# A change to a kernel

A Trainium2 kernel in Tile for eight cores. Each change is traced through the code before it is run; then its result is given, and at the end why.

## The inputs

From the reference program:

~~~python
D_MODEL = 2048
BATCH = 1
SEQ = 256
DEPTH = 2
N_A_LAYERS = DEPTH // 2
N_B_LAYERS = DEPTH - N_A_LAYERS
EPS = 1e-6
GLA_HEADS = 4
GLA_KEY_DIM = D_MODEL // 2
GLA_VAL_DIM = D_MODEL
GLA_HEAD_K = GLA_KEY_DIM // GLA_HEADS
GLA_HEAD_V = GLA_VAL_DIM // GLA_HEADS
GLA_GATE_RANK = 16
GLA_GATE_NORMALIZER = 16.0
GLA_CHUNK = 64
MOBA_HEADS = 16
MOBA_HEAD_DIM = D_MODEL // MOBA_HEADS
MOBA_BLOCK = 256
MOBA_TOPK = 3
MOBA_Q_CHUNK = 32
REL_BUCKETS = 32
REL_MAX_DISTANCE = 128
FFN_HIDDEN = ((8 * D_MODEL // 3 + 255) // 256) * 256
CONV_WIDTH = 3
kernel_name = "yoco_gla_moba_convffn_t5bias"
_drawn_inputs = setup_float32
def setup_float32(seed: int = 0) -> dict:
    key = jax.random.key(0)
    ks = jax.random.split(key, 21)
    f32 = jnp.float32
    def nrm(k, shape, scale):
        return jax.random.normal(k, shape, f32) * scale
    def gain(k, shape):
        return 1.0 + 0.02 * jax.random.normal(k, shape, f32)
    D, KD, VD, R = D_MODEL, GLA_KEY_DIM, GLA_VAL_DIM, GLA_GATE_RANK
    HD = MOBA_HEADS * MOBA_HEAD_DIM
    F = FFN_HIDDEN
    return {
        "x": nrm(ks[0], (BATCH, SEQ, D), 1.0),
        "gla_norm": gain(ks[1], (N_A_LAYERS, D)),
        "gla_w_in": nrm(ks[2], (N_A_LAYERS, D, 2 * KD + 2 * VD), D ** -0.5),
        "gla_gk_w1": nrm(ks[3], (N_A_LAYERS, D, R), D ** -0.5),
        "gla_gk_w2": nrm(ks[4], (N_A_LAYERS, R, KD), R ** -0.5),
        "gla_gk_b": nrm(ks[5], (N_A_LAYERS, KD), 0.1),
        "gla_o_norm": gain(ks[6], (N_A_LAYERS, GLA_HEAD_V)),
        "gla_w_out": nrm(ks[7], (N_A_LAYERS, VD, D), VD ** -0.5),
        "kv_norm": gain(ks[8], (D,)),
        "kv_w": nrm(ks[9], (D, 2 * HD), D ** -0.5),
        "k_norm_w": gain(ks[10], (MOBA_HEAD_DIM,)),
        "moba_norm": gain(ks[11], (N_B_LAYERS, D)),
        "moba_w_q": nrm(ks[12], (N_B_LAYERS, D, HD), D ** -0.5),
        "moba_q_norm": gain(ks[13], (N_B_LAYERS, MOBA_HEAD_DIM)),
        "moba_w_out": nrm(ks[14], (N_B_LAYERS, HD, D), HD ** -0.5),
        "rel_bias": nrm(ks[15], (REL_BUCKETS, MOBA_HEADS), 0.2),
        "ffn_norm": gain(ks[16], (DEPTH, D)),
        "ffn_w_up": nrm(ks[17], (DEPTH, D, 2 * F), D ** -0.5),
        "ffn_conv_w": nrm(ks[18], (DEPTH, CONV_WIDTH, 2 * F), CONV_WIDTH ** -0.5),
        "ffn_conv_b": nrm(ks[19], (DEPTH, 2 * F), 0.02),
        "ffn_w_down": nrm(ks[20], (DEPTH, F, D), F ** -0.5),
    }
def setup_float32(seed=0):
    import zlib
    import numpy as np
    out = dict(_drawn_inputs(seed))
    spreads = {}
    factors = {'gla_o_norm': 4.389,
     'kv_norm': 8.0,
     'k_norm_w': 8.0,
     'moba_norm': 8.0,
     'moba_q_norm': 8.0,
     'ffn_norm': 3.051,
     'ffn_conv_b': 3.02,
     'rel_bias': 3.101}
    for name, (base, spread) in spreads.items():
        noise = np.random.default_rng([zlib.crc32(name.encode()), seed]).standard_normal(out[name].shape)
        drawn = base * np.exp(spread * noise) if base else spread * noise
        out[name] = __import__('jax').numpy.asarray(drawn.astype(out[name].dtype))
    for name, factor in factors.items():
        out[name] = (out[name] * factor).astype(out[name].dtype)
    return out
def setup_inputs():
    return {k: jnp.asarray(v).astype(jnp.bfloat16) for k, v in setup_float32(0).items()}
~~~

## The kernel

This version passes the check below. Parts that the changes do not touch are left out, as marked.

~~~python
import math
import ml_dtypes
import numpy as np
import concourse.bass as bass
from concourse import mybir
ACT = mybir.ActivationFunctionType
ALU = mybir.AluOpType
AX = mybir.AxisListType
BF = mybir.dt.bfloat16
F32 = mybir.dt.float32
HF = mybir.dt.float16
G8 = [list(range(8))]
C8 = ("core_a", "core_b", "hbm")
EPS = 1e-6
H = 128
FH = 704
def input_shard_spec():
    return {
        "gla_gk_w2": (None, None, ("core_a", "core_b")),
        "gla_gk_b": (None, ("core_a", "core_b")),
        "gla_o_norm": (None, "hbm"),
        "gla_w_out": (None, None, C8),
# ... lines 23 to 43 left out
def kernel(tc, ins, outs):
    nc = tc.nc
    out = outs[0]
    mm = nc.tensor.matmul
    V, S, P = nc.vector, nc.scalar, nc.gpsimd
# ... lines 49 to 54 left out
    with ExitStack() as st:
        cst = st.enter_context(tc.sbuf_pool(name="cst", bufs=1))
        wp = st.enter_context(tc.sbuf_pool(name="wp", bufs=1))
        wk = st.enter_context(tc.sbuf_pool(name="wk", bufs=2))
        rcv = st.enter_context(tc.sbuf_pool(name="rcv", bufs=1))
        ps = st.enter_context(tc.psum_pool(name="ps", bufs=1))
        drp = st.enter_context(tc.tile_pool(name="drp", bufs=1, space=bass.MemoryType.DRAM))
        st.enter_context(tc.manual_schedule())
        oall = [rcv.tile([128, 8, 2, H], HF, name=f"oall{i}") for i in range(2)]
        hall = [rcv.tile([128, 8, 2, H], HF, name=f"hall{i}") for i in range(2)]
        o5 = [rcv.tile([128, 8, 2, H], HF, name=f"o5{i}") for i in range(2)]
        hid1 = [rcv.tile([128, 8, 3, H], HF, name=f"hid1{i}") for i in range(2)]
        hid2 = [rcv.tile([128, 8, 3, H], HF, name=f"hid2{i}") for i in range(2)]
        fin = [o5[i][:].bitcast(BF).rearrange("p c m t -> p c (m t)") for i in range(2)]
        dnr = [hid1[i][:].rearrange("p c j t -> p (c j t)")[:, 0:2048].rearrange("p (c f) -> p c f", c=8) for i in range(2)]
        dns = [hid2[i][:].rearrange("p c j t -> p (c j t)")[:, 0:2048].rearrange("p (c f) -> p c f", c=8) for i in range(2)]
        ssr = [rcv.tile([128, 8, 1], F32, name=f"ssr{i}") for i in range(8)]
        idf = cst.tile([128, 128], F32, name="idf")
        P.memset(idf[:], 1.0)
        P.affine_select(out=idf[:], in_=idf[:], pattern=[[1, 128]], compare_op=ALU.is_equal, fill=0.0, base=0, channel_multiplier=-1)
        idb = cst.tile([128, 128], BF, name="idb")
        V.tensor_copy(idb[:], idf[:])
        idh = cst.tile([128, 128], HF, name="idh")
        V.tensor_copy(idh[:], idf[:])
        x = ins["x"]
        xb = wp.tile([128, 5, 2048], BF, name="xb", tag="wd")
        xt = [xb[:, i, :] for i in range(2)]
        xw = [xb[:, 2 + i, :].bitcast(HF).rearrange("p (j t) -> p j t", j=16) for i in range(2)]
        for i in range(2):
            nc.scalar.dma_start(out=xt[i], in_=x[0, i * H:(i + 1) * H, :])
        pid = nc.sync.partition_id()
        head = nc.sync.snap(pid // 2)
        gnorm = cst.tile([128, 16], BF, name="gnorm")
        nc.scalar.dma_start(out=gnorm[:], in_=ins["gla_norm"][0, :].rearrange("(p j) -> p j", p=128))
        w1 = cst.tile([128, 16, 16], BF, name="w1")
        nc.scalar.dma_start(out=w1[:], in_=ins["gla_gk_w1"][0, :, :].rearrange("(p j) r -> p j r", p=128))
        w2 = cst.tile([17, 256], BF, name="w2")
        nc.scalar.dma_start(out=w2[0:16, :], in_=ins["gla_gk_w2"][0, :, :])
        nc.scalar.dma_start(out=w2[16:17, :], in_=ins["gla_gk_b"][0:1, :])
        warm = cst.tile([1, 1], F32, name="warm")
        V.memset(warm[:], 0.0)
        S.activation(warm[:], warm[:], ACT.Exp)
        shared = [t[:] for t in (*oall, *hall, *o5, *hid1, *hid2, *ssr)]
        cc = st.enter_context(tc.collective(replica_groups=G8, shared_outs=shared, sems=30))
        sems = list(cc.sems)
        def bcast(dst, src, a2a=False):
            s = sems.pop(0)
            if a2a:
                n = cc.remote_dma_broadcast_einops(dst, src, remote_sem=s, rearrange="R p S f -> S p R f")
            else:
                n = cc.remote_dma_broadcast_einops(dst, src, remote_sem=s, repeat="R p f -> S p R f")
            cc.wait_inc(s, n, acquire=[dst])
        def w8(nm):
            return wp.tile([128, 16, 256], BF, name=nm, tag="w8", bufs=5)
        wi = ins["gla_w_in"]
        def load_in(nm, off):
            t = w8(nm)
            nc.sync.dma_start(out=t[:], in_=wi[0, :, bass.ds(off, 256)].rearrange("(p j) c -> p j c", p=128))
            return t
        wv = wp.tile([128, 16, 272], BF, name="wv", tag="up01")
# ... lines 115 to 118 left out
        vec = cst.tile([12, 128], BF, name="vec")
        relb = cst.tile([33, 2], BF, name="relb")
        V.memset(relb[:], 1.0)
        oht = cst.tile([33, 384], BF, name="oht")
        pmask = cst.tile([128, 8], F32, name="pmask")
        nc.sync.dma_start(out=pmask[:], in_=pm_d[bass.ds(pid, 1), :].partition_broadcast(128))
        xs = cst.tile([128, 2, 256], BF, name="xs")
        nc.sync.dma_start(out=xs[:], in_=x[0, :, bass.ds(pid * 256, 256)].rearrange("(i p) c -> p i c", p=128))
        cvw = cst.tile([16, FH], BF, name="cvw")
# ... lines 128 to 131 left out
        def gate(d, g):
            if g is not None:
                tc.add_manual_dep(d.ins, g.ins.name, mybir.DependencyInfo(mybir.DependencyClass.Sync, mybir.DependencyReason.DATA), reason="pace")
        def load_w8(nm, src, g=None):
            t = w8(nm)
            d = nc.sync.dma_start(out=t[:], in_=src.rearrange("(k p) c -> p k c", p=128))
            gate(d, g)
            return t
        CW = (384, 320)
        def up_tiles(L):
            return {(au, ci): wp.tile([128, 16, 384 if (au, ci) != (1, 1) else 320], BF, name=f"up{L}{au}{ci}", tag=f"up{au}{ci}")
                    for ci in range(2) for au in range(2)}
        def up_piece(L, up, n, g=None):
            ci, au, kh = n // 4, (n // 2) % 2, n % 2
            w = CW[ci]
            src = ins["ffn_w_up"][L, kh * 1024:(kh + 1) * 1024, bass.ds(pid * FH + (au * 8 * FH + ci * 384), w)]
            d = nc.sync.dma_start(out=up[au, ci][:, kh * 8:(kh + 1) * 8, 0:w], in_=src.rearrange("(k p) c -> p k c", p=128))
            gate(d, g)
        def load_down(L, g=None):
            if L == 0:
                t = wp.tile([128, 5, 2048], BF, name="wd0", tag="wd")
                th = th0
                wsrc = ins["ffn_w_down"]
                for j in range(5):
                    d = nc.sync.dma_start(out=t[:, j, :], in_=wsrc[0, bass.ds(pid * FH + j * 128, 128), :])
                    gate(d, g)
                nc.sync.dma_start(out=th[64:128, :], in_=wsrc[0, bass.ds(pid * FH + 640, 64), :])
                return t, th
            t = wp.tile([128, 8, 5, 256], BF, name=f"wd{L}", tag="wd")
            th = wp.tile([128, 8, 256], BF, name=f"wdh{L}", tag="wdh")
            cs = bass.ds(pid * 256, 256)
            for c in range(8):
                d = nc.sync.dma_start(out=t[:, c, :, :], in_=ins["ffn_w_down"][L, c * FH:c * FH + 640, cs].rearrange("(j p) n -> p j n", p=128))
                gate(d, g)
            d = nc.sync.dma_start(out=th[64:128, :, :], in_=ins["ffn_w_down"][L, :, cs].rearrange("(c r) n -> r c n", r=FH)[640:704, :, :])
            return t, th
        onf = cst.tile([128, 128], F32, name="onf")
        V.memset(onf[:], 1.0)
        onb = cst.tile([128, 128], BF, name="onb")
        V.memset(onb[:], 1.0)
        nhalf = cst.tile([128, 1], F32, name="nhalf")
        V.memset(nhalf[:], -0.5)
        th0 = wp.tile([128, 2048], BF, name="wdh0", tag="wdh")
        V.memset(th0[0:64, :], 0.0)
        smask = cst.tile([128, 4, 64], F32, name="smask")
# ... lines 177 to 179 left out
        for i in range(2):
            t = cst.tile([17, 128], HF, name=f"tsb{i}")
            V.memset(t[:], 1.0)
            tsb.append(t)
        def mmt(shape, dt=F32, nm="mm"):
            return ps.tile(shape, dt, name=nm, tag="mm", bufs=5)
        def smt(shape, dt=F32, nm="sm"):
            return ps.tile(shape, dt, name=nm, tag="sm", bufs=3)
        def bc2(ap, n):
            return ap.unsqueeze(1).to_broadcast([128, n, ap.shape[-1]])
        def bcast_col(col, nm):
            dg = wk.tile([128, 128], F32, name="dg", tag="dg")
            V.tensor_scalar(dg[:], idf[:], col, None, ALU.mult)
            p = smt([128, 128], nm="bcp")
            mm(p[:], onf[:], dg[:], start=True, stop=True)
            return p
        h = cst.tile([128, 2, 256], F32, name="h")
        rtok = []
        for i in range(2):
            ss = wk.tile([128, 1], F32, name="xss")
            S.activation(xb[:, 4, :], xt[i], ACT.Square, accum_out=ss[:])
            for b in range(2):
                pt = ps.tile([128, 8, 128], BF, name="ptr", tag="mm", bufs=5)
                xv = xt[i].rearrange("t (p j) -> t p j", j=16)
                for j in range(8):
                    nc.tensor.transpose(pt[:, j, :], xv[:, :, b * 8 + j], idb[:])
                V.tensor_tensor(xw[i][:, b * 8:(b + 1) * 8, :], pt[:], gnorm[:, b * 8:(b + 1) * 8].unsqueeze(2).to_broadcast([128, 8, 128]), ALU.mult)
            ms = wk.tile([128, 1], F32, name="xms")
            P.tensor_scalar(ms[:], ss[:], 1.0 / 2048, EPS, ALU.mult, ALU.add)
            rs = cst.tile([128, 1], F32, name=f"xrs{i}")
            P.tensor_tensor(rs[:], ms[:], nhalf[:], ALU.pow)
            rtok.append(rs)
        V.tensor_copy(wv[:, :, 256:272], w1[:])
        for r0, r1, ap in ((0, 2, ins["gla_o_norm"][0, :]), (6, 8, ins["ffn_norm"][0, :]), (2, 4, ins["kv_norm"][:]),
                           (4, 6, ins["moba_norm"][0, :]), (8, 10, ins["ffn_norm"][1, :]), (10, 11, ins["k_norm_w"][:]),
                           (11, 12, ins["moba_q_norm"][0, :])):
            P.dma_start(out=vec[r0:r1, :], in_=ap.rearrange("(m p) -> m p", p=128))
        P.dma_start(out=relb[0:32, :], in_=ins["rel_bias"][:, :])
        P.dma_start(out=oht[:], in_=oh_d[:, :])
        vt = []
        tkt = []
        for i in range(2):
# ... lines 222 to 224 left out
            v = cst.tile([128, 256], HF, name=f"vt{i}", tag=f"gv{i}")
            S.activation(v[:], p[:, 0:256], ACT.Copy, scale=rtok[i][:])
            vt.append(v)
            t = wk.tile([128, 16], HF, name="tkt")
            V.tensor_scalar(t[:], p[:, 256:272], rtok[i][:], None, ALU.mult)
            tkt.append(t)
        for i in range(2):
            pt = smt([16, 128], HF, nm="tps")
            nc.tensor.transpose(pt[:], tkt[i][:], idh[:])
            V.tensor_copy(tsb[i][0:16, :], pt[:])
        def proj_T(w, i, nm, mid=None):
            p = mmt([128, 2, 128], nm=nm)
            for m in range(2):
                for j in range(16):
                    mm(p[:, m, :], w[:, j, m * 128:(m + 1) * 128], xw[i][:, j, :], start=(j == 0), stop=(j == 15))
                if mid is not None and m == 0:
                    mid()
            return p
        gke = []
        pgs = []
        def gk_start():
            for i in range(2):
                pg = smt([128, 2, 128], nm="gkp")
                for m in range(2):
                    mm(pg[:, m, :], w2[:, m * 128:(m + 1) * 128], tsb[i][:], start=True, stop=True)
                e = wk.tile([128, 256], F32, name="gke", tag="s0")
                pgf = pg[:].rearrange("p m t -> p (m t)")
                S.activation(e[:], pgf, ACT.Abs)
                S.activation(e[:], e[:], ACT.Exp, scale=-1.0)
                gke.append(e)
                pgs.append(pgf)
        pqs = [proj_T(wq, 0, "pq", gk_start)]
        rbc = []
        for i in range(2):
            bp = bcast_col(rtok[i][:], "rb")
            rb = cst.tile([128, 128], F32, name=f"rbc{i}", tag=f"gr{i}")
# ... lines 261 to 266 left out
        for i in range(2):
            ls = wk.tile([128, 256], F32, name="gkls", tag="s1")
            V.scalar_tensor_tensor(ls[:], pgs[i], 0.0, gke[i][:], ALU.min, ALU.subtract)
            b = wk.tile([128, 4, 64], F32, name="gkb", tag="s2")
            V.tensor_tensor_scan(b[:].rearrange("p c t -> p (c t)"), smask[:].rearrange("p c t -> p (c t)"), ls[:], 0.0, ALU.mult, ALU.add)
            d = wk.tile([128, 4, 64], F32, name="gkd", tag="s3")
            V.tensor_tensor(d[:], b[:, :, 63:64].to_broadcast([128, 4, 64]), b[:], ALU.subtract)
            eb = wk.tile([128, 2, 128], F32, name=f"eb{i}", tag="s5")
            S.activation(eb[:].rearrange("p m (c t) -> p (m c) t", c=2), b[:], ACT.Exp, scale=1.0 / 16)
            en = wk.tile([128, 2, 128], F32, name=f"en{i}", tag="s6")
            S.activation(en[:].rearrange("p m (c t) -> p (m c) t", c=2), b[:], ACT.Exp, scale=-1.0 / 16)
            ee = wk.tile([128, 2, 128], F32, name=f"ee{i}", tag="s7")
            S.activation(ee[:].rearrange("p m (c t) -> p (m c) t", c=2), d[:], ACT.Exp, scale=1.0 / 16)
            dc = cst.tile([128, 2, 2], F32, name=f"dc{i}")
# ... lines 281 to 290 left out
        KE = cst.tile([128, 2, 128], F32, name="KE", tag="g0")
        QX = cst.tile([128, 2, 128], F32, name="QX", tag="g1")
        for i in range(2):
            pq = pqs[i]
            q = cst.tile([128, 2, 128], F32, name=f"qd{i}")
# ... lines 296 to 300 left out
        for i in range(2):
            pk = proj_T(wkk, i, "pk")
            ka = cst.tile([128, 2, 128], F32, name=f"KA{i}", tag=f"ga{i}")
            kb = cst.tile([128, 2, 128], F32, name=f"KB{i}")
# ... lines 305 to 313 left out
        vecs = cst.tile([128, 12], F32, name="vecs")
        qnw = cst.tile([128, 1], F32, name="qnw")
        onw = cst.tile([128, 2], F32, name="onw")
        def small_vecs():
            pvv = smt([128, 12], BF, nm="pvec")
            nc.tensor.transpose(pvv[:], vec[:], idb[0:12, 0:12])
            V.tensor_copy(vecs[:], pvv[:])
            V.tensor_scalar(qnw[:], vecs[:, 11:12], 128.0 ** -0.5, None, ALU.mult)
            V.tensor_scalar(onw[:], vecs[:, 0:2], 0.5, None, ALU.mult)
            for i in range(2):
                pxs = smt([128, 2, 128], BF, nm="pxs")
                for m in range(2):
                    nc.tensor.transpose(pxs[:, m, :], xs[:, i, m * 128:(m + 1) * 128], idb[:])
                V.tensor_copy(h[:, :, i * H:(i + 1) * H], pxs[:])
        bias = cst.tile([128, 2, 256], BF, name="bias")
        skew = cst.tile([128, 2, 384], BF, name="skew", tag="ga0")
        def build_bias():
            rbl = cst.tile([33, 2, 128], BF, name="rbl")
            V.tensor_copy(rbl[:], relb[:].unsqueeze(2).to_broadcast([33, 2, 128]))
            for hd in range(2):
                pb = smt([128, 384], nm="pb")
                mm(pb[:], rbl[:, hd, :], oht[:], start=True, stop=True)
                V.tensor_copy(skew[:, hd, :], pb[:])
        def load_bias():
            scr = drp.tile([2, 128 * 384], BF, name="scr")
            nc.sync.dma_start(out=scr[:, :].rearrange("h (q j) -> q h j", j=384), in_=skew[:])
            nc.sync.dma_start(out=bias[:], in_=scr[:, 127:127 + 128 * 383].rearrange("h (q j) -> q h j", j=383)[:, :, 0:256])
        def gla_scores(i):
# ... lines 342 to 346 left out
            a = cst.tile([128, 128], HF, name=f"att{i}")
# ... lines 348 to 350 left out
            if i == 1:
                for j in range(2):
                    mm(p[:, 1, :], KE[:, j, :], QX[:, j, :], start=(j == 0), stop=(j == 1))
                ax = cst.tile([128, 128], HF, name="attx")
                S.copy(ax[:], p[:, 1, :])
            return a, ax
        def gla_out(i, a, ax):
            p = mmt([128, 2, 128], nm="pO")
            for m in range(2):
                if i == 1:
                    mm(p[:, m, :], vt[0][:, m * 128:(m + 1) * 128], ax[:], start=True, stop=False)
                mm(p[:, m, :], vt[i][:, m * 128:(m + 1) * 128], a[:], start=(i == 0), stop=True)
            sq = wk.tile([128, 2, 128], BF, name="osq", tag="s3")
            S.activation(sq[:], p[:], ACT.Square)
            return p, sq
        def col_sum(sq, nm):
            p = smt([128, 1], nm="cs")
            for m in range(2):
                mm(p[:], sq[:, m, :], onb[:, 0:1], start=(m == 0), stop=(m == 1))
            r = wk.tile([128, 1], F32, name="csr")
            d = V.tensor_copy(r[:], p[:])
            return r, d
        ssi = [0]
        def send_ss(rd):
            r, _ = rd
            t = ssr[ssi[0]]
            ssi[0] += 1
            bcast(t[:], r[:])
            return t
        def proj_g(pgt, i, m):
            for j in range(16):
                mm(pgt[:, m, :], wg[:, j, m * 128:(m + 1) * 128], xw[i][:, j, :], start=(j == 0), stop=(j == 15))
        def gla_gate(pgt, p, i):
            g = wk.tile([128, 2, 128], F32, name="gg", tag="s0")
            V.tensor_tensor(g[:], pgt[:], bc2(rbc[i][:], 2), ALU.mult)
            e = wk.tile([128, 2, 128], F32, name="ge", tag="s1")
            S.activation(e[:], g[:], ACT.Tanh, scale=0.5)
            V.scalar_tensor_tensor(e[:], e[:], 1.0, g[:], ALU.add, ALU.mult)
            o = wk.tile([128, 2, 128], F32, name="og", tag="s4")
            for m in range(2):
                V.scalar_tensor_tensor(o[:, m, :], e[:, m, :], onw[:, m:m + 1], p[:, m, :], ALU.mult, ALU.mult)
            return o
        def gla_rstd(sr):
            tmp = wk.tile([128, 8], F32, name="ptmp")
            V.tensor_tensor(tmp[:], sr[:].rearrange("p r o -> p (r o)"), pmask[:], ALU.mult)
            s1 = wk.tile([128, 1], F32, name="ps1")
            V.reduce_sum(s1[:], tmp[:], AX.X)
            V.tensor_scalar(s1[:], s1[:], 1.0 / 512, EPS, ALU.mult, ALU.add)
            P.tensor_tensor(s1[:], s1[:], nhalf[:], ALU.pow)
            return s1
        def gla_send(s1, o, i):
            bp = bcast_col(s1[:], "ob")
            pl = wk.tile([128, 2, 128], HF, name="opl", tag="s7")
            d = V.tensor_tensor(pl[:], o[:], bc2(bp[:], 2), ALU.mult)
            bcast(oall[i][:].rearrange("p c m t -> p c (m t)"), pl[:].rearrange("p m t -> p (m t)"))
            return d
# ... lines 407 to 415 left out
        rA = col_sum(sqA, "o")
        srA = send_ss(rA)
        aB, axB = gla_scores(1)
        proj_g(pgB, 1, 1)
        s1A = gla_rstd(srA)
        pB, sqB = gla_out(1, aB, axB)
        dA = gla_send(s1A, oA, 0)
        rB = col_sum(sqB, "o")
        srB = send_ss(rB)
        oB = gla_gate(pgB, pB, 1)
        build_bias()
        s1B = gla_rstd(srB)
        dB = gla_send(s1B, oB, 1)
        wo = load_w8("wo", ins["gla_w_out"][0, :, :])
        up0 = up_tiles(0)
        for n in range(4):
            up_piece(0, up0, n)
        up_piece(0, up0, 4, rA[1])
        up_piece(0, up0, 5, dA)
        up_piece(0, up0, 6, dB)
        load_bias()
        cw = cst.tile([128, 6, 16], F32, name="cw")
        pcw = smt([128, 6, 16], BF, nm="pcw")
        for j in range(5):
            nc.tensor.transpose(pcw[:, j, :], cvw[:, j * 128:(j + 1) * 128], idb[0:16, 0:16])
        pcw2 = smt([128, 2, 16], BF, nm="pcw2")
        nc.tensor.transpose(pcw2[:, 0, :], cvw[:, 576:704], idb[0:16, 0:16])
        nc.tensor.transpose(pcw2[0:64, 1, :], cvw[:, 640:704], idb[0:16, 0:16])
        V.tensor_copy(cw[:, 0:5, 0:8], pcw[:, 0:5, 0:8])
        V.tensor_scalar(cw[:, 0:5, 8:16], pcw[:, 0:5, 8:16], 0.5, None, ALU.mult)
        V.tensor_copy(cw[0:64, 5, 0:8], pcw2[0:64, 1, 0:8])
        V.tensor_scalar(cw[64:128, 5, 0:8], pcw2[64:128, 0, 8:16], 0.5, None, ALU.mult)
        def resid_send(p, i, sends):
            sl = slice(i * H, (i + 1) * H)
            V.tensor_tensor(h[:, :, sl], p, h[:, :, sl], ALU.add)
            first = None
            for n, (dst, vi) in enumerate(sends):
                pl = wk.tile([128, 2, 128], HF, name="hpl", tag="s6" if n == 0 else "s5")
                S.activation(pl[:, 0, :], h[:, 0, sl], ACT.Copy, scale=vecs[:, vi:vi + 1])
                d = V.tensor_scalar(pl[:, 1, :], h[:, 1, sl], vecs[:, vi + 1:vi + 2], None, ALU.mult)
                first = first or d
                bcast(dst[:].rearrange("p c m t -> p c (m t)"), pl[:].rearrange("p m t -> p (m t)"))
            sq = wk.tile([128, 2, 128], BF, name="hsq", tag="s7")
            S.activation(sq[:], h[:, :, sl], ACT.Square)
            return sq, d
        def out_proj(w, src, i, nm):
            p = mmt([128, 2, 128], nm=nm)
            for m in range(2):
                for k in range(16):
                    mm(p[:, m, :], w[:, k, m * 128:(m + 1) * 128], src[i][:, k // 2, k % 2, :], start=(k == 0), stop=(k == 15))
            return p
        def tok_stat(ssx):
            s1 = wk.tile([128, 1], F32, name="ts1", bufs=4)
            V.reduce_sum(s1[:], ssx[:].rearrange("p r o -> p (r o)"), AX.X)
            V.tensor_scalar(s1[:], s1[:], 1.0 / 2048, EPS, ALU.mult, ALU.add)
            return s1
        def tok_rstd(ms):
            rs = wk.tile([128, 1], F32, name="trs", bufs=4)
            P.tensor_tensor(rs[:], ms[:], nhalf[:], ALU.pow)
            return rs
        ssx = [None, None]
        pa = out_proj(wo, oall, 0, "pwo")
        sqa, gA = resid_send(pa[:], 0, [(hall[0], 6)])
        up_piece(0, up0, 7, gA)
        pb_ = out_proj(wo, oall, 1, "pwo")
        ssx[0] = send_ss(col_sum(sqa, "h"))
        sqb, gB = resid_send(pb_[:], 1, [(hall[1], 6)])
        hbuf = cst.tile([128, 11, 2 + 256], HF, name="hbuf")
        V.memset(hbuf[:, :, 0:2], 0.0)
        class Up:
            def __init__(self, L, i, up, send):
                self.L, self.i, self.up, self.send = L, i, up, send
                self.rb = wk.tile([128, 128], F32, name="frb", tag="frb")
                self.pay = [wk.tile([128, 3, 128], HF, name=f"hp{k}", tag=f"s{4 + k}") for k in range(2)]
                self.lo = 2 + i * H
                self.pend = None
                self.last = None
            def stats(self):
                rs = tok_rstd(tok_stat(ssx[self.i]))
                bp = bcast_col(rs[:], "fb")
                S.copy(self.rb[:], bp[:])
            def wcol(self, j, au, t):
                L = self.L
                if j == 5:
                    au = 0
                c = au * 8 + (L * 3 + t if t < 3 else 6 + L)
                return cw[:, j, c:c + 1]
            def tile(self, j, hook=None):
                L, i, up, lo = self.L, self.i, self.up, self.lo
                p = mmt([128, 2, 128], nm="pup")
                ci, o = j // 3, (j % 3) * 128
                na = 2 if j < 5 else 1
                if j == 5 and i == 0:
                    V.tensor_copy(up[0, 1][:, :, 320:384], up[1, 1][:, :, 256:320])
                for au in range(na):
                    w = 128
                    for k in range(16):
                        mm(p[:, au, :], up[au, ci][:, k, o:o + w], hall[i][:, k // 2, k % 2, :], start=(k == 0), stop=(k == 15))
                    if hook is not None and au == 0:
                        hook()
                acc = wk.tile([128, 2, 128], F32, name="acc", tag=f"s{j % 2}")
                hb = hbuf[:, 2 * j:2 * j + na, :]
                V.tensor_tensor(hb[:, :, lo:lo + H], p[:, 0:na, :], bc2(self.rb[:], na), ALU.mult)
                for au in range(na):
                    S.activation(acc[:, au, :], hb[:, au, lo:lo + H], ACT.Identity, bias=self.wcol(j, au, 3), scale=self.wcol(j, au, 2))
                self.flush()
                for t in (1, 0):
                    for au in range(na):
                        V.scalar_tensor_tensor(acc[:, au, :], hb[:, au, lo - 2 + t:lo - 2 + t + H], self.wcol(j, au, t), acc[:, au, :], ALU.mult, ALU.add)
                si = wk.tile([128, 2, 128], F32, name="si", tag="s2")
                if j < 5:
                    S.activation(si[:, 0, :], acc[:, 0, :], ACT.Tanh, scale=0.5)
                else:
                    S.activation(si[64:128, 0, :], acc[0:64, 0, :], ACT.Tanh, scale=0.5)
                    S.activation(si[64:128, 1, :], acc[0:64, 0, :], ACT.Copy)
                self.pend = (j, acc, si)
            def flush(self):
                if self.pend is None:
                    return
                j, acc, si = self.pend
                self.pend = None
                dst = self.pay[j // 3][:, j % 3, :]
                if j < 5:
                    V.scalar_tensor_tensor(si[:, 1, :], si[:, 0, :], 1.0, acc[:, 0, :], ALU.add, ALU.mult)
                    self.last = V.tensor_tensor(dst, si[:, 1, :], acc[:, 1, :], ALU.mult)
                else:
                    V.memset(dst[0:64, :], 0.0)
                    V.scalar_tensor_tensor(si[64:128, 1, :], si[64:128, 0, :], 1.0, si[64:128, 1, :], ALU.add, ALU.mult)
                    self.last = V.tensor_tensor(dst[64:128, :], si[64:128, 1, :], acc[64:128, 0, :], ALU.mult)
                if self.send and j in (2, 5):
                    dstb = (hid1 if j == 2 else hid2)[self.i]
                    bcast(dstb[:].rearrange("p c j t -> p c (j t)"), self.pay[j // 3][:].rearrange("p j t -> p (j t)"))
        uA, uB = Up(0, 0, up0, False), Up(0, 1, up0, False)
        def hookA():
            ssx[1] = send_ss(col_sum(sqb, "h"))
            uA.stats()
        uA.tile(0, hookA)
        uA.tile(1)
        uA.tile(2)
        wd, wdh = load_down(0)
        wkvk = load_w8("wkvk", ins["kv_w"][:, bass.ds(pid * 256, 256)])
        wkvv = load_w8("wkvv", ins["kv_w"][:, bass.ds(pid * 256 + 2048, 256)])
        wqq = load_w8("wqq", ins["moba_w_q"][0, :, :])
        wmo = load_w8("wmo", ins["moba_w_out"][0, :, :])
        uB.tile(0, uB.stats)
        uB.tile(1)
        uB.tile(2)
        for j in range(3, 6):
            uA.tile(j)
            uB.tile(j)
        up1 = up_tiles(1)
        uA.flush()
        uB.flush()
        def down0(u, i, hook=None):
            d = None
            for c in range(8):
                p = mmt([128, 2, 128], nm="pdn")
                for m in range(2):
                    n0 = c * 256 + m * 128
                    for j in range(6):
                        l = wd[:, j, n0:n0 + 128] if j < 5 else wdh[:, n0:n0 + 128]
                        mm(p[:, m, :], l, u.pay[j // 3][:, j % 3, :], start=(j == 0), stop=(j == 5))
                pf = p[:].rearrange("p m t -> p (m t)")
                if c % 2:
                    d = V.tensor_copy(dns[i][:, c, :], pf)
                else:
                    S.copy(dns[i][:, c, :], pf)
                if c == 5 and hook is not None:
                    hook()
            bcast(dnr[i], dns[i], a2a=True)
            return d
        def sum8(i):
            p = mmt([128, 2, 128], nm="ps8")
            for r in range(8):
                mm(p[:].rearrange("p m t -> p (m t)"), idh[:], dnr[i][:, r, :], start=(r == 0), stop=(r == 7))
            return p
        for n in range(2):
            up_piece(1, up1, n)
        kA = down0(uA, 0)
        up_piece(1, up1, 2, kA)
        st2 = {}
        def hookD():
            p = sum8(0)
            st2[0] = resid_send(p[:], 0, [(hall[0], 2), (oall[0], 4)])
            up_piece(1, up1, 3, st2[0][1])
        kB = down0(uB, 1, hookD)
        up_piece(1, up1, 4, kB)
        ssx[0] = send_ss(col_sum(st2[0][0], "h"))
        kn = cst.tile([128, 2, 256], HF, name="kn", tag="g0")
        vm = [None, None]
        qn = [None, None]
        rsx = [None, None]
        etx = [None, None]
        def pr(p, o, w, src, i):
            for k in range(16):
                mm(p[:, o:o + 256], src[i][:, k // 2, k % 2, :], w[:, k, :], start=(k == 0), stop=(k == 15))
        def stat(i):
            ms = tok_stat(ssx[i])
            rsx[i] = tok_rstd(ms)
            etx[i] = wk.tile([128, 1], F32, name="et")
            V.tensor_scalar(etx[i][:], ms[:], EPS, None, ALU.mult)
        def pvm(i):
            pv = mmt([128, 256], nm="pmv")
            pr(pv, 0, wkvv, hall, i)
            v = cst.tile([128, 256], HF, name=f"vm{i}", tag=f"gv{i}")
            S.activation(v[:], pv[:], ACT.Copy, scale=rsx[i][:])
            vm[i] = v
        def norm(i, p):
            sq = wk.tile([128, 128], BF, name="qsq", tag="s0")
            ss = wk.tile([128, 4], F32, name="qss")
            for a in range(4):
                S.activation(sq[:], p[:, a * 128:(a + 1) * 128], ACT.Square, accum_out=ss[:, a:a + 1])
            V.tensor_scalar(ss[:], ss[:], 1.0 / 128, etx[i][:], ALU.mult, ALU.add)
            P.tensor_tensor(ss[:], ss[:], nhalf[:].to_broadcast([128, 4]), ALU.pow)
            y = wk.tile([128, 4, 128], HF, name="qy", tag="s5")
            V.tensor_tensor(y[:], p[:].rearrange("p (a f) -> p a f", a=4), ss[:].unsqueeze(2).to_broadcast([128, 4, 128]), ALU.mult)
            return y
        def norm_T(i, y):
            pt = smt([128, 4, 128], HF, nm="qkT")
            for a in range(4):
                nc.tensor.transpose(pt[:, a, :], y[:, a, :], idh[:])
            q = cst.tile([128, 2, 128], HF, name=f"qn{i}", tag=f"gr{i}")
            V.tensor_scalar(q[:], pt[:, 0:2, :], qnw[:], None, ALU.mult)
            V.tensor_scalar(kn[:, :, i * H:(i + 1) * H], pt[:, 2:4, :], vecs[:, 10:11], None, ALU.mult)
            qn[i] = q
        def scores(i):
            ns = 128 * (i + 1)
            p = mmt([128, 2, ns], nm="psc")
            for hd in range(2):
                mm(p[:, hd, :], qn[i][:, hd, :], kn[:, hd, 0:ns], start=True, stop=False)
                mm(p[:, hd, :], idb[:], bias[:, hd, 256 - ns:256], start=False, stop=True)
            nm = wk.tile([128, 2], F32, name="nmx")
            V.tensor_reduce(nm[:], p[:], AX.X, ALU.max, negate=True)
            pe = wk.tile([128, 2, 256], BF, name="pe", tag="s2")
            sm = wk.tile([128, 2], F32, name="psum")
            for hd in range(2):
                S.activation(pe[:, hd, 0:ns], p[:, hd, :], ACT.Exp, bias=nm[:, hd:hd + 1], accum_out=sm[:, hd:hd + 1])
            V.reciprocal(sm[:], sm[:])
            for hd in range(2):
                V.tensor_scalar(pe[:, hd, 0:ns], pe[:, hd, 0:ns], sm[:, hd:hd + 1], None, ALU.mult)
            return pe
        def attn_out(i, pe):
            ptt = smt([128, 2, 2, 128], BF, nm="ptt")
            pts = wk.tile([128, 2, 2, 128], BF, name="pts", tag="s3")
            po = mmt([128, 2, 128], nm="pmo")
            for hd in range(2):
                for s in range(i + 1):
                    nc.tensor.transpose(ptt[:, hd, s, :], pe[:, hd, s * 128:(s + 1) * 128], idb[:])
                V.tensor_copy(pts[:, hd, 0:i + 1, :], ptt[:, hd, 0:i + 1, :])
            for hd in range(2):
                for s in range(i + 1):
                    mm(po[:, hd, :], vm[s][:, hd * 128:(hd + 1) * 128], pts[:, hd, s, :], start=(s == 0), stop=(s == i))
            pl = wk.tile([128, 2, 128], HF, name="mopl", tag="s4")
            d = V.tensor_copy(pl[:], po[:])
            bcast(o5[i][:].rearrange("p c m t -> p c (m t)"), pl[:].rearrange("p m t -> p (m t)"))
            return d
        pqA = mmt([128, 512], nm="pqk")
        pr(pqA, 256, wkvk, hall, 0)
        p = sum8(1)
        st2[1] = resid_send(p[:], 1, [(hall[1], 2), (oall[1], 4)])
        up_piece(1, up1, 5, st2[1][1])
        pr(pqA, 0, wqq, oall, 0)
        stat(0)
        ssx[1] = send_ss(col_sum(st2[1][0], "h"))
        yA = norm(0, pqA)
        pvm(0)
        pqB = mmt([128, 512], nm="pqk")
        pr(pqB, 256, wkvk, hall, 1)
        pr(pqB, 0, wqq, oall, 1)
        stat(1)
        norm_T(0, yA)
        yB = norm(1, pqB)
        peA = scores(0)
        pvm(1)
        norm_T(1, yB)
        mA = attn_out(0, peA)
        up_piece(1, up1, 6, mA)
        peB = scores(1)
        mB = attn_out(1, peB)
        up_piece(1, up1, 7, mB)
        pa = out_proj(wmo, o5, 0, "pmw")
        sqa, gA = resid_send(pa[:], 0, [(hall[0], 8)])
        pb_ = out_proj(wmo, o5, 1, "pmw")
        ssx[0] = send_ss(col_sum(sqa, "h"))
        sqb, gB = resid_send(pb_[:], 1, [(hall[1], 8)])
        wd1, wdh1 = load_down(1, gB)
        uA, uB = Up(1, 0, up1, True), Up(1, 1, up1, True)
        h3t = oall[0][:].bitcast(F32).rearrange("p c m t -> p (c m t)")[:, 0:512].rearrange("p (i f) -> p i f", i=2)
        uA.tile(0, hookA)
        for j in range(1, 6):
            uA.tile(j)
        uA.flush()
        for i in range(2):
            pt = smt([128, 256], nm="h3p")
            for m in range(2):
                nc.tensor.transpose(pt[:, m * 128:(m + 1) * 128], h[:, m, i * H:(i + 1) * H], idf[:])
            V.tensor_copy(h3t[:, i, :], pt[:])
        uB.tile(0, uB.stats)
        for j in range(1, 6):
            uB.tile(j)
        uB.flush()
        for i in range(2):
            p = mmt([128, 256], nm="pfd")
            n = 0
            for j in range(6):
                for c in range(8):
                    ht = (hid1 if j < 3 else hid2)[i][:, c, j % 3, :]
                    if j < 5:
                        l, r = ht, wd1[:, c, j, :]
                    else:
                        l, r = ht[64:128, :], wdh1[64:128, c, :]
                    mm(p[:], l, r, start=(n == 0), stop=(n == 47))
                    n += 1
            ob = wk.tile([128, 256], BF, name="ob", tag="s4")
            V.tensor_tensor(ob[:], p[:], h3t[:, i, :], ALU.add)
            bcast(fin[i], ob[:])
            nc.sync.dma_start(out=out[0, i * H:(i + 1) * H, :], in_=o5[i][:].bitcast(BF).rearrange("p c m t -> p (c m t)"))
~~~

## The check

Each version is built for the chip and then run in the instruction-level simulator with its race detector on. The run must end, and the outputs must be finite and agree with the reference within bounds. A version can fail by a data race, a semaphore race, a deadlock, NaN or inf, wrong values, a read of memory that it has not written, or a refusal by the build. The simulator fills memory that was never written with NaN and refuses most reads of bytes that still belong to an earlier tile. Tile gives a tile its slot at its first write; tiles of one tag take their slots in the order in which the code first writes them, while other ready work may be reordered; a deadlock over slots is found when the kernel is built.

## Change 1, to the kernel above

~~~diff
--- before.py
+++ after.py
@@ -80,14 +80,15 @@
         xb = wp.tile([128, 5, 2048], BF, name="xb", tag="wd")
         xt = [xb[:, i, :] for i in range(2)]
         xw = [xb[:, 2 + i, :].bitcast(HF).rearrange("p (j t) -> p j t", j=16) for i in range(2)]
+        w1 = cst.tile([128, 16, 16], BF, name="w1")
         for i in range(2):
             nc.scalar.dma_start(out=xt[i], in_=x[0, i * H:(i + 1) * H, :])
+            if i == 0:
+                nc.scalar.dma_start(out=w1[:], in_=ins["gla_gk_w1"][0, :, :].rearrange("(p j) r -> p j r", p=128))
         pid = nc.sync.partition_id()
         head = nc.sync.snap(pid // 2)
         gnorm = cst.tile([128, 16], BF, name="gnorm")
         nc.scalar.dma_start(out=gnorm[:], in_=ins["gla_norm"][0, :].rearrange("(p j) -> p j", p=128))
-        w1 = cst.tile([128, 16, 16], BF, name="w1")
-        nc.scalar.dma_start(out=w1[:], in_=ins["gla_gk_w1"][0, :, :].rearrange("(p j) r -> p j r", p=128))
         w2 = cst.tile([17, 256], BF, name="w2")
         nc.scalar.dma_start(out=w2[0:16, :], in_=ins["gla_gk_w2"][0, :, :])
         nc.scalar.dma_start(out=w2[16:17, :], in_=ins["gla_gk_b"][0:1, :])
@@ -95,7 +96,7 @@
         V.memset(warm[:], 0.0)
         S.activation(warm[:], warm[:], ACT.Exp)
         shared = [t[:] for t in (*oall, *hall, *o5, *hid1, *hid2, *ssr)]
-        cc = st.enter_context(tc.collective(replica_groups=G8, shared_outs=shared, sems=30))
+        cc = st.enter_context(tc.collective(replica_groups=G8, shared_outs=shared, sems=32))
         sems = list(cc.sems)
         def bcast(dst, src, a2a=False):
             s = sems.pop(0)
@@ -193,6 +194,7 @@
             p = smt([128, 128], nm="bcp")
             mm(p[:], onf[:], dg[:], start=True, stop=True)
             return p
+        P.tensor_copy(wv[:, :, 256:272], w1[:])
         h = cst.tile([128, 2, 256], F32, name="h")
         rtok = []
         for i in range(2):
@@ -209,7 +211,6 @@
             rs = cst.tile([128, 1], F32, name=f"xrs{i}")
             P.tensor_tensor(rs[:], ms[:], nhalf[:], ALU.pow)
             rtok.append(rs)
-        V.tensor_copy(wv[:, :, 256:272], w1[:])
         for r0, r1, ap in ((0, 2, ins["gla_o_norm"][0, :]), (6, 8, ins["ffn_norm"][0, :]), (2, 4, ins["kv_norm"][:]),
                            (4, 6, ins["moba_norm"][0, :]), (8, 10, ins["ffn_norm"][1, :]), (10, 11, ins["k_norm_w"][:]),
                            (11, 12, ins["moba_q_norm"][0, :])):
@@ -423,7 +424,6 @@
         rB = col_sum(sqB, "o")
         srB = send_ss(rB)
         oB = gla_gate(pgB, pB, 1)
-        build_bias()
         s1B = gla_rstd(srB)
         dB = gla_send(s1B, oB, 1)
         wo = load_w8("wo", ins["gla_w_out"][0, :, :])
@@ -433,7 +433,6 @@
         up_piece(0, up0, 4, rA[1])
         up_piece(0, up0, 5, dA)
         up_piece(0, up0, 6, dB)
-        load_bias()
         cw = cst.tile([128, 6, 16], F32, name="cw")
         pcw = smt([128, 6, 16], BF, nm="pcw")
         for j in range(5):
@@ -458,11 +457,13 @@
             sq = wk.tile([128, 2, 128], BF, name="hsq", tag="s7")
             S.activation(sq[:], h[:, :, sl], ACT.Square)
             return sq, d
-        def out_proj(w, src, i, nm):
+        def out_proj(w, src, i, nm, mid=None):
             p = mmt([128, 2, 128], nm=nm)
             for m in range(2):
                 for k in range(16):
                     mm(p[:, m, :], w[:, k, m * 128:(m + 1) * 128], src[i][:, k // 2, k % 2, :], start=(k == 0), stop=(k == 15))
+                if mid is not None and m == 0:
+                    mid()
             return p
         def tok_stat(ssx):
             s1 = wk.tile([128, 1], F32, name="ts1", bufs=4)
@@ -473,13 +474,16 @@
             rs = wk.tile([128, 1], F32, name="trs", bufs=4)
             P.tensor_tensor(rs[:], ms[:], nhalf[:], ALU.pow)
             return rs
+        build_bias()
         ssx = [None, None]
         pa = out_proj(wo, oall, 0, "pwo")
         sqa, gA = resid_send(pa[:], 0, [(hall[0], 6)])
         up_piece(0, up0, 7, gA)
-        pb_ = out_proj(wo, oall, 1, "pwo")
-        ssx[0] = send_ss(col_sum(sqa, "h"))
+        def ss_a():
+            ssx[0] = send_ss(col_sum(sqa, "h"))
+        pb_ = out_proj(wo, oall, 1, "pwo", ss_a)
         sqb, gB = resid_send(pb_[:], 1, [(hall[1], 6)])
+        load_bias()
         hbuf = cst.tile([128, 11, 2 + 256], HF, name="hbuf")
         V.memset(hbuf[:, :, 0:2], 0.0)
         class Up:
@@ -490,6 +494,7 @@
                 self.lo = 2 + i * H
                 self.pend = None
                 self.last = None
+                self.ps = {}
             def stats(self):
                 rs = tok_rstd(tok_stat(ssx[self.i]))
                 bp = bcast_col(rs[:], "fb")
@@ -500,19 +505,22 @@
                     au = 0
                 c = au * 8 + (L * 3 + t if t < 3 else 6 + L)
                 return cw[:, j, c:c + 1]
-            def tile(self, j, hook=None):
-                L, i, up, lo = self.L, self.i, self.up, self.lo
+            def mm(self, j, hook=None):
+                i, up = self.i, self.up
                 p = mmt([128, 2, 128], nm="pup")
                 ci, o = j // 3, (j % 3) * 128
                 na = 2 if j < 5 else 1
-                if j == 5 and i == 0:
-                    V.tensor_copy(up[0, 1][:, :, 320:384], up[1, 1][:, :, 256:320])
                 for au in range(na):
                     w = 128
                     for k in range(16):
                         mm(p[:, au, :], up[au, ci][:, k, o:o + w], hall[i][:, k // 2, k % 2, :], start=(k == 0), stop=(k == 15))
                     if hook is not None and au == 0:
                         hook()
+                self.ps[j] = p
+            def ew(self, j):
+                lo = self.lo
+                na = 2 if j < 5 else 1
+                p = self.ps[j]
                 acc = wk.tile([128, 2, 128], F32, name="acc", tag=f"s{j % 2}")
                 hb = hbuf[:, 2 * j:2 * j + na, :]
                 V.tensor_tensor(hb[:, :, lo:lo + H], p[:, 0:na, :], bc2(self.rb[:], na), ALU.mult)
@@ -546,23 +554,25 @@
                     dstb = (hid1 if j == 2 else hid2)[self.i]
                     bcast(dstb[:].rearrange("p c j t -> p c (j t)"), self.pay[j // 3][:].rearrange("p j t -> p (j t)"))
         uA, uB = Up(0, 0, up0, False), Up(0, 1, up0, False)
-        def hookA():
+        def ss_b():
             ssx[1] = send_ss(col_sum(sqb, "h"))
-            uA.stats()
-        uA.tile(0, hookA)
-        uA.tile(1)
-        uA.tile(2)
+        def run_up(seq):
+            prev = None
+            for u, j, hook in seq:
+                u.mm(j, hook)
+                if prev is not None:
+                    prev[0].ew(prev[1])
+                prev = (u, j)
+            prev[0].ew(prev[1])
+        def uh_copy():
+            V.tensor_copy(up0[0, 1][:, :, 320:384], up0[1, 1][:, :, 256:320])
         wd, wdh = load_down(0)
         wkvk = load_w8("wkvk", ins["kv_w"][:, bass.ds(pid * 256, 256)])
         wkvv = load_w8("wkvv", ins["kv_w"][:, bass.ds(pid * 256 + 2048, 256)])
         wqq = load_w8("wqq", ins["moba_w_q"][0, :, :])
         wmo = load_w8("wmo", ins["moba_w_out"][0, :, :])
-        uB.tile(0, uB.stats)
-        uB.tile(1)
-        uB.tile(2)
-        for j in range(3, 6):
-            uA.tile(j)
-            uB.tile(j)
+        run_up([(uA, 0, ss_b), (uA, 1, uA.stats), (uA, 2, None), (uB, 0, uB.stats), (uB, 1, None), (uB, 2, None),
+                (uA, 3, uh_copy), (uB, 3, None), (uA, 4, None), (uA, 5, None), (uB, 4, None), (uB, 5, None)])
         up1 = up_tiles(1)
         uA.flush()
         uB.flush()
@@ -580,7 +590,7 @@
                     d = V.tensor_copy(dns[i][:, c, :], pf)
                 else:
                     S.copy(dns[i][:, c, :], pf)
-                if c == 5 and hook is not None:
+                if c == 3 and hook is not None:
                     hook()
             bcast(dnr[i], dns[i], a2a=True)
             return d
@@ -589,17 +599,14 @@
             for r in range(8):
                 mm(p[:].rearrange("p m t -> p (m t)"), idh[:], dnr[i][:, r, :], start=(r == 0), stop=(r == 7))
             return p
-        for n in range(2):
+        for n in range(4):
             up_piece(1, up1, n)
         kA = down0(uA, 0)
-        up_piece(1, up1, 2, kA)
         st2 = {}
         def hookD():
             p = sum8(0)
             st2[0] = resid_send(p[:], 0, [(hall[0], 2), (oall[0], 4)])
-            up_piece(1, up1, 3, st2[0][1])
         kB = down0(uB, 1, hookD)
-        up_piece(1, up1, 4, kB)
         ssx[0] = send_ss(col_sum(st2[0][0], "h"))
         kn = cst.tile([128, 2, 256], HF, name="kn", tag="g0")
         vm = [None, None]
@@ -620,10 +627,15 @@
             v = cst.tile([128, 256], HF, name=f"vm{i}", tag=f"gv{i}")
             S.activation(v[:], pv[:], ACT.Copy, scale=rsx[i][:])
             vm[i] = v
-        def norm(i, p):
+        def k_squares(p):
+            ss = wk.tile([128, 4], F32, name="qss")
+            sq = wk.tile([128, 128], BF, name="ksq", tag="s1")
+            for a in range(2, 4):
+                S.activation(sq[:], p[:, a * 128:(a + 1) * 128], ACT.Square, accum_out=ss[:, a:a + 1])
+            return ss
+        def norm(i, p, ss):
             sq = wk.tile([128, 128], BF, name="qsq", tag="s0")
-            ss = wk.tile([128, 4], F32, name="qss")
-            for a in range(4):
+            for a in range(2):
                 S.activation(sq[:], p[:, a * 128:(a + 1) * 128], ACT.Square, accum_out=ss[:, a:a + 1])
             V.tensor_scalar(ss[:], ss[:], 1.0 / 128, etx[i][:], ALU.mult, ALU.add)
             P.tensor_tensor(ss[:], ss[:], nhalf[:].to_broadcast([128, 4]), ALU.pow)
@@ -641,20 +653,21 @@
         def scores(i):
             ns = 128 * (i + 1)
             p = mmt([128, 2, ns], nm="psc")
+            nm = wk.tile([128, 2], F32, name="nmx")
+            pe = wk.tile([128, 2, 256], BF, name="pe", tag="s2")
+            sm = wk.tile([128, 2], F32, name="psum")
             for hd in range(2):
                 mm(p[:, hd, :], qn[i][:, hd, :], kn[:, hd, 0:ns], start=True, stop=False)
                 mm(p[:, hd, :], idb[:], bias[:, hd, 256 - ns:256], start=False, stop=True)
-            nm = wk.tile([128, 2], F32, name="nmx")
-            V.tensor_reduce(nm[:], p[:], AX.X, ALU.max, negate=True)
-            pe = wk.tile([128, 2, 256], BF, name="pe", tag="s2")
-            sm = wk.tile([128, 2], F32, name="psum")
+                V.tensor_reduce(nm[:, hd:hd + 1], p[:, hd, :], AX.X, ALU.max, negate=True)
+                S.activation(pe[:, hd, 0:ns], p[:, hd, :], ACT.Exp, bias=nm[:, hd:hd + 1], accum_out=sm[:, hd:hd + 1])
+            return pe, sm
+        def attn_out(i, pesm):
+            pe, sm = pesm
+            ns = 128 * (i + 1)
             for hd in range(2):
-                S.activation(pe[:, hd, 0:ns], p[:, hd, :], ACT.Exp, bias=nm[:, hd:hd + 1], accum_out=sm[:, hd:hd + 1])
-            V.reciprocal(sm[:], sm[:])
-            for hd in range(2):
+                V.reciprocal(sm[:, hd:hd + 1], sm[:, hd:hd + 1])
                 V.tensor_scalar(pe[:, hd, 0:ns], pe[:, hd, 0:ns], sm[:, hd:hd + 1], None, ALU.mult)
-            return pe
-        def attn_out(i, pe):
             ptt = smt([128, 2, 2, 128], BF, nm="ptt")
             pts = wk.tile([128, 2, 2, 128], BF, name="pts", tag="s3")
             po = mmt([128, 2, 128], nm="pmo")
@@ -671,20 +684,23 @@
             return d
         pqA = mmt([128, 512], nm="pqk")
         pr(pqA, 256, wkvk, hall, 0)
+        kssA = k_squares(pqA)
         p = sum8(1)
         st2[1] = resid_send(p[:], 1, [(hall[1], 2), (oall[1], 4)])
+        up_piece(1, up1, 4, st2[1][1])
         up_piece(1, up1, 5, st2[1][1])
         pr(pqA, 0, wqq, oall, 0)
         stat(0)
         ssx[1] = send_ss(col_sum(st2[1][0], "h"))
-        yA = norm(0, pqA)
+        yA = norm(0, pqA, kssA)
         pvm(0)
         pqB = mmt([128, 512], nm="pqk")
         pr(pqB, 256, wkvk, hall, 1)
+        kssB = k_squares(pqB)
         pr(pqB, 0, wqq, oall, 1)
         stat(1)
         norm_T(0, yA)
-        yB = norm(1, pqB)
+        yB = norm(1, pqB, kssB)
         peA = scores(0)
         pvm(1)
         norm_T(1, yB)
@@ -695,38 +711,39 @@
         up_piece(1, up1, 7, mB)
         pa = out_proj(wmo, o5, 0, "pmw")
         sqa, gA = resid_send(pa[:], 0, [(hall[0], 8)])
-        pb_ = out_proj(wmo, o5, 1, "pmw")
-        ssx[0] = send_ss(col_sum(sqa, "h"))
+        pb_ = out_proj(wmo, o5, 1, "pmw", ss_a)
         sqb, gB = resid_send(pb_[:], 1, [(hall[1], 8)])
         wd1, wdh1 = load_down(1, gB)
         uA, uB = Up(1, 0, up1, True), Up(1, 1, up1, True)
         h3t = oall[0][:].bitcast(F32).rearrange("p c m t -> p (c m t)")[:, 0:512].rearrange("p (i f) -> p i f", i=2)
-        uA.tile(0, hookA)
-        for j in range(1, 6):
-            uA.tile(j)
-        uA.flush()
-        for i in range(2):
-            pt = smt([128, 256], nm="h3p")
-            for m in range(2):
-                nc.tensor.transpose(pt[:, m * 128:(m + 1) * 128], h[:, m, i * H:(i + 1) * H], idf[:])
-            V.tensor_copy(h3t[:, i, :], pt[:])
-        uB.tile(0, uB.stats)
-        for j in range(1, 6):
-            uB.tile(j)
+        def h3_tok():
+            for i in range(2):
+                pt = smt([128, 256], nm="h3p")
+                for m in range(2):
+                    nc.tensor.transpose(pt[:, m * 128:(m + 1) * 128], h[:, m, i * H:(i + 1) * H], idf[:])
+                S.copy(h3t[:, i, :], pt[:])
+        def uh_copy1():
+            V.tensor_copy(up1[0, 1][:, :, 320:384], up1[1, 1][:, :, 256:320])
+        run_up([(uA, 0, ss_b), (uA, 1, uA.stats), (uA, 2, None), (uA, 3, uB.stats), (uA, 4, uh_copy1), (uA, 5, h3_tok)]
+               + [(uB, j, uA.flush if j == 0 else None) for j in range(6)])
         uB.flush()
         for i in range(2):
-            p = mmt([128, 256], nm="pfd")
-            n = 0
-            for j in range(6):
-                for c in range(8):
-                    ht = (hid1 if j < 3 else hid2)[i][:, c, j % 3, :]
-                    if j < 5:
-                        l, r = ht, wd1[:, c, j, :]
-                    else:
-                        l, r = ht[64:128, :], wdh1[64:128, c, :]
-                    mm(p[:], l, r, start=(n == 0), stop=(n == 47))
-                    n += 1
-            ob = wk.tile([128, 256], BF, name="ob", tag="s4")
-            V.tensor_tensor(ob[:], p[:], h3t[:, i, :], ALU.add)
-            bcast(fin[i], ob[:])
-            nc.sync.dma_start(out=out[0, i * H:(i + 1) * H, :], in_=o5[i][:].bitcast(BF).rearrange("p c m t -> p (c m t)"))
+            fo = o5[i][:].bitcast(BF).rearrange("p c m t -> p (c m t)")
+            for q in range(2):
+                w = 128
+                p = mmt([128, w], nm="pfd")
+                n = 0
+                for j in range(6):
+                    for c in range(8):
+                        ht = (hid1 if j < 3 else hid2)[i][:, c, j % 3, :]
+                        if j < 5:
+                            l, r = ht, wd1[:, c, j, q * w:(q + 1) * w]
+                        else:
+                            l, r = ht[64:128, :], wdh1[64:128, c, q * w:(q + 1) * w]
+                        mm(p[:], l, r, start=(n == 0), stop=(n == 47))
+                        n += 1
+                ob = wk.tile([128, w], BF, name="ob", tag="s4")
+                V.tensor_tensor(ob[:], p[:], h3t[:, i, q * w:(q + 1) * w], ALU.add)
+                dst = fo[:, q * 1024:(q + 1) * 1024].rearrange("p (c f) -> p c f", c=8)
+                bcast(dst, ob[:])
+                nc.sync.dma_start(out=out[0, i * H:(i + 1) * H, :].rearrange("t (c a f) -> t c a f", c=8, a=2)[:, :, q, :], in_=dst)
~~~

### Trace

1. The diff in order:
 - The `w1` load moves between the two `x` loads.
 - `sems` goes from 30 to 32.
 - The `w1` to `wv` copy moves from `V` to `P` and earlier.
 - `build_bias` and `load_bias` (tag `ga0`, PSUM `sm`, DRAM `scr`) move later.
 - `out_proj` gains `mid`; `ss_a` sends `ssx[0]`.
 - `Up.tile` splits into `mm` and `ew`, driven by `run_up`; the column copy becomes `uh_copy`.
 - `down0`'s hook moves from c=5 to c=3; `up_piece` calls for layer 1 move.
 - `norm` splits off `k_squares` (tag `s1`).
 - `scores`/`attn_out` work per head, with normalisation in `attn_out`.
 - Layer 1 uses `run_up`, with `h3_tok` and `uA.flush` as hooks.
 - The final projection is split into two 128-column halves, each with its own broadcast.

2. `P.tensor_copy(wv[:, :, 256:272], w1[:])`: both operands are in SBUF, so GpSimd may touch them. `w1` has been created and its DMA issued far above. The remaining `wv` load is in left-out lines; the projection reads `p[:, 256:272]` later, after the copy. Closed by the copy preceding that loop.

3. Semaphores. `send_ss` runs 2 (GLA) + 2 + 2 + 2 = 8 times, matching the eight `ssr`. `gla_send` gives 2, `resid_send` 2 + 4 + 2 = 8, `down0` 2, `attn_out` 2, and the hidden sends, if all are issued, 4. The output gives 4 in place of 2. The total is 30, within 32. No pop reaches an empty list.

4. `skew` shares tag `ga0` with `KA0`. `build_bias()` now stands after both `gla_scores` calls, so `KA0`'s printed users precede it (`gla_scores` is partly left out). `load_bias()` still follows `build_bias()` and precedes `scores(0)`, the first reader of `bias`.

5. Does `def mm(self, j, hook=None)` capture the inner call `mm(p[:, au, :], ...)`? A class body is not an enclosing scope for its methods, so the inner name is the kernel's `mm = nc.tensor.matmul`. Closed.

6. Layer 0 `run_up`. The first trip issues A0's matmuls and `ss_b`. The second issues A1's with `uA.stats`, then `ew` A0, so `rb` is written before `bc2(self.rb[:], na)`. B0's matmuls carry `uB.stats`; `ew` B0 comes one trip later. `uh_copy` runs in A3, before A5 reads columns 256:384; columns 320:384 are therefore present. The `ew` order is A0 A1 A2 B0 B1 B2 A3 B3 A4 A5 B4 B5, so each B j finds the two preceding `hbuf` columns from A j.

7. Slots in layer 0, two per tag. When A5 writes `acc` (`s1`), only B3's `acc` is pending in that tag. When B5 does, only A5's is. For `si` (`s2`), A5 and B3, then A5 and B4, then A5 and B5 are live: never more than two. The lines `uA.flush()` and `uB.flush()` after `run_up` close A5 and B5. Layer 0 is complete.

8. `down0` at c=3: `sum8(0)` reads `dnr[0]`, whose broadcast `down0(uA, 0)` issued. `k_squares` fills `ss` columns 2:4 and `norm` columns 0:2, so all four are written before `V.tensor_scalar(ss[:], ...)`. `scores` at i=1 puts both heads in one bank: 2 × 256 × 4 = 2048 bytes. Head 1's `start=True` clears bits and not data, as the Trainium skill's PSUM page states, and head 0's group is already finished. Tile orders the engines on that bank. `attn_out` scales `pe` before transposing it.

9. Layer 1 `run_up`, by hand. The trip for (uA,5) issues A5's matmuls with `h3_tok`, then `ew(4)`, leaving `pend = A4`. The trip for (uB,0) calls `u.mm(j, hook)` first. The hook is `uA.flush`, called inside `mm` after au=0. What is pending then? A4, because `prev[0].ew(prev[1])` for A5 runs only after `u.mm` returns. So the hook flushes A4: j=4, no broadcast. Then `uA.ew(5)` runs; its own `self.flush()` finds `None`, and it sets `self.pend = (5, acc, si)`.

10. Does any later line flush A5? Trips (uB,1) to (uB,5) call `uB.ew`, whose `self.flush()` belongs to uB. After the loop stands only `uB.flush()`. The removed block held `uA.flush()` after A's last tile. So `if self.send and j in (2, 5)` is never reached with j=5 for uA: the broadcast into `hid2[0]` is not issued, on any core, since all cores run this code. Its semaphore wait is absent too, so nothing hangs; 29 semaphores are popped, correcting step 3.

11. What does the tail read? For i=0 and j in 3..5 it uses `hid2[0][:, c, j % 3, :]`. The tile has 8 × 3 × 128 = 3072 columns. The only earlier writer is `dns[0]`, the first 2048 columns, filled in `down0(uA, 0)`. For j=3 the block begins at c × 384: c=5 ends at 2048, all old staging data; c=6 starts at 2304, beyond anything written. `rcv` has one buffer and the tile has its own name, so no other printed line writes columns 2048:3071. The matmul for j=3, c=6 reads bytes never written. Those are NaN in the simulator, and would run through `pfd` to `ob` and the output.

12. Remaining places. `h3_tok` writes `oall[0]` after its last reader `pr(pqA, 0, wqq, oall, 0)`. The final `dst` has shape [128, 8, 128], and `out` split as c=8, a=2, f=128 matches it. No further fault appears.

13. Weighing: the lost flush is certain on every schedule and is met at the tail's first half, i=0, q=0. No earlier fault was found. The first event is the read of unwritten `hid2[0]` columns; NaN in the output is its consequence. The forecast is a failure as a read of memory never written, with NaN as the neighbouring label.

Verdict before the run: it reads memory that it has not written, or goes out of bounds (chance of passing: 3 in 100).

### Result

The version read memory that it had not written, or went out of bounds.

~~~text
concourse.bass_interp.WorkerFailure: Worker process crashed during simulation: 2 (exit code 1), 6 (exit code 1)
Worker 2 raised RuntimeError: Attempt to read data for sbuf tensor hid20_121 (id: 14) accessed memory that's uninitialized
(The other workers' errors are in this exception's `raised`, and on stderr.)
~~~

## Trying a fix

Steps 9 to 11 found it. Workers 2 and 6 crashed; worker 2's message names `hid20_121`, the tile `hid2[0]`. The tail reads it without the j=5 broadcast, because `uA.flush` in trip (uB,0) precedes `uA.ew(5)`. One trip later, that hook finds A5 pending.

~~~diff
--- before.py
+++ after.py
@@ -726,5 +726,5 @@
             V.tensor_copy(up1[0, 1][:, :, 320:384], up1[1, 1][:, :, 256:320])
         run_up([(uA, 0, ss_b), (uA, 1, uA.stats), (uA, 2, None), (uA, 3, uB.stats), (uA, 4, uh_copy1), (uA, 5, h3_tok)]
-               + [(uB, j, uA.flush if j == 0 else None) for j in range(6)])
+               + [(uB, j, uA.flush if j == 1 else None) for j in range(6)])
         uB.flush()
         for i in range(2):
~~~

`uA.ew(5)` itself flushes A4, and the hook in trip (uB,1) then flushes A5 and issues the broadcast into `hid2[0]`. It precedes `uB.ew(0)`, so tags `s1` and `s2` hold no extra live tile. Pops rise from 29 to 30, within 32. The remaining risk is a fault in the split tail, whose half-row broadcasts and output copies the crash kept hidden; shapes and slots there agree on paper. Chance of passing: 87 in 100.

The patched version passed the check.

The run confirms that flushing A5 in trip (uB,1) satisfies the check and that the split tail hid no second failure there; the patched version was not run on a chip. The patch cures the fault: the missing broadcast is now issued. It gives up no part of the change, since `uA.ew(5)` itself flushes A4. Layer 0 needs no mending, because its flushes follow `run_up`.

## Why change 1 failed

The rule that only written bytes may be read comes from the check. Nothing held the tail back: `cc.wait_inc` only declares a coming count, for which this core's later accesses of the acquired buffer wait, and none was declared for the missing broadcast. Before the change `uA.flush()` followed A's last `tile`. By the code the output on a chip would be wrong too (not run): the kernel would multiply stale staging data and leftover bytes into the output.

The trace in hindsight. The forecast was right. Steps 9 and 10 decided it, and step 11's columns and the count of 29 semaphores recount correctly.

False: step 11, that the unwritten bytes "would run through `pfd` to `ob` and the output", repeated in step 13 as "NaN in the output is its consequence". The read itself was refused, so no such product reached `ob`.

Steps 2 and 4 rest partly on left-out lines (the `wv` load and projection, `gla_scores`). The failing run shows that the program was built, so no slot deadlock was found while building; the patched version supports the other closings in the check only.

To carry over. When a method is split into matmul and deferred elementwise halves, replay each moved flush against the pending state at the moment its hook runs, and confirm that the last tile's send is still issued.
